# A change to a kernel

A Trainium2 kernel in raw Bass. Each change is traced through the code before it is run; then its result is given, and at the end why.

## The inputs

From the reference program:

~~~python
D_MODEL = 1024
BATCH = 1
SEQ = 1024
DEPTH = 1
N_MIXERS = 2
MLSTM_HEADS = 4
MLSTM_DK = 128
MLSTM_DV = D_MODEL // MLSTM_HEADS
MLSTM_CHUNK = 128
QK_WIDTH = MLSTM_HEADS * MLSTM_DK
V_WIDTH = MLSTM_HEADS * MLSTM_DV
N_GATE_COLS = 4 * MLSTM_HEADS
MLSTM_IN_WIDTH = 2 * QK_WIDTH + 2 * V_WIDTH + N_GATE_COLS
FORGET_BIAS = 3.0
POOL_WINDOWS = (2, 4, 8, 16)
POOL_GROUPS = len(POOL_WINDOWS)
POOL_GROUP_WIDTH = D_MODEL // POOL_GROUPS
D_FF = 4 * D_MODEL
PLE_DIM = 256
N_MLSTM_LAYERS = (DEPTH + N_MIXERS - 1) // N_MIXERS
N_POOL_LAYERS = DEPTH // N_MIXERS
EPS = 1e-6
RWKV_HEADS = 8
RWKV_HEAD_DIM = 64
RWKV_WIDTH = RWKV_HEADS * RWKV_HEAD_DIM
DECAY_LORA = 64
ICLR_LORA = 64
GN_EPS = 64e-5
ATT_HEADS = 8
ATT_HEAD_DIM = 64
ATT_WIDTH = ATT_HEADS * ATT_HEAD_DIM
KV_LATENT = 128
IDX_HEADS = 8
IDX_HEAD_DIM = 64
TOPK_MAX = 256
Q_BLOCK = 128
NUM_BUCKETS = 32
MAX_DISTANCE = 128
NORM_EPS = 1e-6
N_SHIFT = 3 * RWKV_WIDTH + DECAY_LORA + ICLR_LORA
N_IN = sum(COL_SIZES)
def setup_inputs(seed=0):
    out = dict(first_inputs(seed))
    for name, value in second_inputs(seed + 1).items():
        if name != "x":
            out[name + "_2"] = value
    return out
def setup_inputs(seed=0):
    import zlib
    import numpy as np
    out = dict(_drawn_inputs(seed))
    spreads = {}
    factors = {'norm_ple': 8.0,
     'ple_gate_b': 8.0,
     'ada_b_2': 5.023,
     'norm_g_2': 4.541,
     'w2_2': 5.173,
     'a0_2': 2.76,
     'k_k_2': 74.681,
     'k_a_2': 3.061,
     'lnx_g_2': 58.431,
     'lnx_b_2': 200.0,
     'kv_norm_g_2': 8.0,
     'w_uk_2': 4.048,
     'rel_bias_2': 23.42}
    for name, (base, spread) in spreads.items():
        noise = np.random.default_rng([zlib.crc32(name.encode()), seed]).standard_normal(out[name].shape)
        drawn = base * np.exp(spread * noise) if base else spread * noise
        out[name] = __import__('jax').numpy.asarray(drawn.astype(out[name].dtype))
    for name, factor in factors.items():
        out[name] = (out[name] * factor).astype(out[name].dtype)
    return out
~~~

## The kernel

This version passes the check below. Parts that the changes do not touch are left out, as marked.

~~~python
import numpy as np
import concourse.bass as bass
from concourse import mybir
from concourse.alu_op_type import AluOpType as ALU
F32 = mybir.dt.float32
F32R = mybir.dt.float32r
ACT = mybir.ActivationFunctionType
AX = mybir.AxisListType.X
P = 128
T = 1024
D = 1024
HALF = 512
KT = D // P
# ... lines 14 to 34 left out
PARAMS = [("norm_mix", 8), ("norm_mlp", 8), ("norm_ple", 8), ("norm_final", 8), ("head_norm", 8),
          ("ple_gate_b", 8), ("c", 8), ("ada_b", 24), ("norm_g", 8), ("mu", 13), ("w0", 4), ("a0", 4),
          ("k_k", 4), ("k_a", 4), ("r_k", 4), ("lnx_g", 4), ("lnx_b", 4), ("kv_norm", 1),
          ("final_g", 8), ("b_gates", 1)]
# ... lines 39 to 42 left out
CONSTS = [("ident", 128), ("ones", 128), ("head_ones", 128), ("causal", 128), ("mask_fwd", 128),
# ... lines 44 to 55 left out
def constant_tile():
# ... lines 57 to 61 left out
    put("ident", (i == j).astype(np.float32))
    put("ones", np.ones((P, P), np.float32))
    put("head_ones", (i // RL == j // RL).astype(np.float32))
    put("causal", np.where(j <= i, 0.0, FAR).astype(np.float32))
# ... lines 66 to 108 left out
def half(hf):
    return slice(hf * HALF, (hf + 1) * HALF)
class Stream:
    def __init__(self, nc, m, name):
        S = new_semaphore(nc)
# ... lines 114 to 120 left out
    def loads(self, sp, weights, units, others=None):
# ... lines 122 to 135 left out
    def hi(self, act, n, s):
        act.wait_ge(self.loaded[s], (n - s) * 8 + 16)
        act.wait_ge(self.products, n * 2)
        self.nc.scalar.copy(self.m.w_hi[:, s, :], self.m.w_raw[:, s, :]).then_inc(self.hi_ready, 1)
    def his(self, act, units):
        act.wait_ge(self.loaded[0], 16)
        self.nc.scalar.copy(self.m.w_hi[:, 0, :], self.m.w_raw[:, 0, :]).then_inc(self.hi_ready, 1)
# ... lines 143 to 158 left out
    def half_products(self, pe, n, s, hf, tiles):
        m, nc = self.m, self.nc
        for k, (bank, xh, xl, first, final) in enumerate(tiles):
# ... lines 162 to 165 left out
            last = nc.tensor.matmul(out, m.w_lo[:, s, w], m.rounded(xh, half(hf)), start=False, stop=final)
# ... lines 167 to 179 left out
    def drain(self, eng, hf, units, take, credit=2, per_unit=None):
# ... lines 181 to 218 left out
class Units:
    def __init__(self, nc, m, name, halves):
        S = new_semaphore(nc)
# ... lines 222 to 230 left out
    def hi(self, act, n):
        act.wait_ge(self.loaded[n % SLOTS], 16 * (n // SLOTS + 1))
        self.nc.scalar.copy(self.m.hi4[:, n % SLOTS, :], self.m.raw4[:, n % SLOTS, :]).then_inc(self.hi_ready, 1)
# ... lines 234 to 243 left out
    def half_product_at(self, pe, n, bank, hi_at, lo_at, ready=None):
# ... lines 245 to 255 left out
    def half_product(self, pe, n, bank, hf, hi, lo, taken, before, ready=None):
# ... lines 257 to 271 left out
def load_scan_rows(sp, m, d, c, q):
    src = m.d["scan_rows"][q, scan_row(d, c):scan_row(d, c) + MH].rearrange("r t -> (r t)")
    sp.dma_start(m.tmp[:, 2 * q + d, :], src.partition_broadcast(P)).then_inc(m.rows_loaded[q][d], 16)
def scan_mask(nc, m, u):
    d = SCAN_UNITS[u][0]
    mask = m.const("mask_bwd" if d else "mask_fwd").unsqueeze(1).to_broadcast([P, MH, L])
    nc.gpsimd.tensor_tensor(m.tmp[:, 4 + d, :].rearrange("p (h t) -> p h t", h=MH), m.tmp[:, d, :].rearrange("p (h t) -> p h t", h=MH),
                            mask, ALU.add).then_inc(m.masked, 1)
def scan_decays(nc, m, act, u):
# ... lines 281 to 283 left out
    for h in range(MH):
        a = m.tmp[:, 4 + d, h * L:(h + 1) * L]
        ins = nc.scalar.activation(a, a, ACT.Exp, bias=m.gcols[:, 0, r + h:r + h + 1], scale=-1.0)
    ins.then_inc(m.decay_ready, 1)
def mlstm_front(nc, m):
    S = new_semaphore(nc)
    earlier = len(IN_USE)
# ... lines 291 to 310 left out
    gates = m.tmp[0:16, 0:2, :]
    rows = [m.tmp[0:64, n, 0:256] for n in range(8)]
# ... lines 313 to 330 left out
    with nc.Block() as block:
# ... lines 332 to 388 left out
        def _(pe):
            def turn_values(n):
                pe.wait_ge(taken, 2 * n + 2)
                for hf in range(2):
                    if n > V1:
                        pe.wait_ge(v_copied, 2 * (n - V1) + hf - 1)
                    for c in range(4):
                        last = nc.tensor.transpose(m.ps[:, 6 + hf, c * P:(c + 1) * P],
                                                   m.chunk(VSLOT + n % 4, slice(hf * HALF + c * P, hf * HALF + (c + 1) * P)), m.const("ident"))
                    last.then_inc(v_turned, 1)
            def turn_keys(c):
# ... lines 400 to 403 left out
                for h in range(MH):
                    last = nc.tensor.transpose(m.ps[:, 6 + c % 2, h * P:(h + 1) * P],
                                               m.chunk(QK + MH + h, slice(c * L, (c + 1) * L)), m.const("ident"))
                last.then_inc(k_turned, 1)
            def squares_summed(k):
                if k == 1:
                    pe.wait_ge(consts_loaded, 16)
                if 1 <= k < 3:
                    pe.wait_ge(all_added, k)
                    nc.tensor.matmul(m.ps[:, 5 + k, :], m.const("ones"), even[:, half(k - 1)], start=True, stop=True
# ... lines 414 to 425 left out
            for n in range(2, FRONT):
# ... lines 427 to 437 left out
                if n == 11:
                    pe.wait_ge(v_copied, 16)
                    pe.wait_ge(exp_ready, 4)
                    for q, r in enumerate((g, w, em)):
                        nc.tensor.transpose(m.ps[:, 6, 64 * q:64 * q + 64], r, m.const("ident")[0:64, 0:64]
                                            ).then_inc(turned, 1)
        @block.scalar
        def _(act):
            def rounded_x(k):
                act.wait_ge(x_loaded[k], 16)
                nc.scalar.mul(m.rounded(XF + k), m.chunk(XR + k), m.par("norm_mix", k)).then_inc(x_hi, 1)
# ... lines 449 to 454 left out
            nc.scalar.copy(m.gcols[:, 0, 0:1], m.chunk(QK, slice(0, 1)))
# ... lines 456 to 468 left out
            for n in range(2, FRONT):
# ... lines 470 to 485 left out
                if V1 <= v < K1:
                    for hf in range(2):
                        act.wait_ge(v_turned, 2 * (v - V1) + hf + 1)
                        h, part = divmod(v - V1, 2)
                        nc.scalar.copy(m.values[:, 4 * hf:4 * hf + 4, h, part * P:(part + 1) * P],
# ... lines 491 to 495 left out
                if n >= Q1:
                    c = 2 * (n - Q1) + 1
                    act.wait_ge(k_turned, c + 1)
                    nc.scalar.copy(m.ktok(c), m.ps[:, 6 + c % 2, :]).then_inc(k_copied[1], 1)
# ... lines 500 to 614 left out
def mlstm_scan(nc, m):
# ... lines 616 to 618 left out
    mxb = [m.tmp[:, d, :] for d in range(2)]
    qi = [m.tmp[:, 2 + d, :] for d in range(2)]
    arg = [m.tmp[:, 4 + d, :] for d in range(2)]
    prob = [m.tmp[:, 6 + d, :] for d in range(2)]
# ... lines 623 to 627 left out
    S = new_semaphore(nc)
    earlier = len(IN_USE)
# ... lines 630 to 650 left out
    with nc.Block() as block:
# ... lines 652 to 670 left out
        def _(pool):
            for u, (d, c, s) in enumerate(units):
# ... lines 673 to 683 left out
        def _(act):
            def take_heads(u):
                d, c, _ = units[u]
                act.wait_ge(den_ready, u + 1)
                for h in range(MH):
                    nc.scalar.mul(head_sum(c, h), num_bank(h), den[:, MH * d + h:MH * d + h + 1]).then_inc(first_taken, 1)
            for u, (d, c, s) in enumerate(units):
# ... lines 691 to 694 left out
                if s < NC - 1:
                    for h in range(MH):
                        r = scan_row(d, c) + h
                        ins = nc.scalar.mul(wv[d][:, h, :], m.values[:, c, h, :], m.gcols[:, 1, r:r + 1])
# ... lines 699 to 706 left out
            for k in range(OG_EARLY):
                nc.scalar.mul(m.rounded(OX + k), m.chunk(ORAW + k), m.par("norm_mix", k)).then_inc(m.o_hi, 1)
        @block.tensor
        def _(pe):
# ... lines 711 to 726 left out
            for u, (d, c, s) in enumerate(units):
# ... lines 728 to 749 left out
        def _(dve):
# ... lines 751 to 790 left out
            for u, (d, c, s) in enumerate(units):
# ... lines 792 to 827 left out
class Mlp:
    def __init__(self, nc, m, x_loaded):
        S = new_semaphore(nc)
# ... lines 831 to 877 left out
    def c12(self, o):
        return self.m.tmp[:, 2 + o, :]
# ... lines 880 to 925 left out
def block_one_tail(nc, m):
    S = new_semaphore(nc)
# ... lines 928 to 966 left out
    R = [m.tmp[:, hf, :] for hf in range(2)]
    sq = [m.tmp[:, 2 + q, :] for q in range(2)]
    sq4 = [m.tmp[:, q, :] for q in (2, 3, 6, 7)]
    S1 = [m.tmp[:, 4 + hf, :] for hf in range(2)]
    S2 = [m.tmp[:, 6 + hf, :] for hf in range(2)]
    acc = [m.tmp[:, 6 + q, :] for q in range(2)]
# ... lines 973 to 978 left out
    ckv_r = [m.tmp[:, 2 + hf, :] for hf in range(2)]
# ... lines 980 to 992 left out
    with nc.Block() as block:
        @block.sync
        def _(sp):
# ... lines 996 to 1004 left out
            def after_attention_unit(i):
# ... lines 1006 to 1017 left out
                elif i == 10:
                    sp.wait_ge(bias_stored, 16)
                    sp.dma_start(m.d["bias_copies"], m.d["bias_rows"].unsqueeze(1).to_broadcast([AH, P, NDIST])
# ... lines 1021 to 1108 left out
        def _(pe):
# ... lines 1110 to 1113 left out
            def token_sums(bank, tile):
                return nc.tensor.matmul(m.ps[:, bank, :], m.const("ones"), tile, start=True, stop=True)
            def turn_heads(f):
                for hf in range(2):
# ... lines 1118 to 1121 left out
                    for c in range(4):
                        last = nc.tensor.transpose(m.ps[:, 4 + q % 4, c * P:(c + 1) * P],
                                                   m.chunk(HS + 4 * hf + c, slice(f * P, (f + 1) * P)), m.const("ident"))
# ... lines 1125 to 1132 left out
            def ada_columns(f):
                pe.wait_ge(ada_added, 8 * f)
                pe.wait_ge(mlp.taken, taken_before(f) + 2 * PAIRS + 1)
                for c in range(2):
                    for t in range(4):
                        ins = nc.tensor.matmul(m.ps[:, PAIRS, 4 * c + t:4 * c + t + 1], acc[c][:, t * P:(t + 1) * P],
                                               m.const("ones")[:, 0:1], start=True, stop=True)
                ins.then_inc(ada_turned, 1)
            def block_sum(tile, t, col):
                return nc.tensor.matmul(m.ps[:, 6, col:col + 1], tile[:, t * P:(t + 1) * P], m.const("ones")[:, 0:1],
                                        start=True, stop=True)
            def block_spread(bank, stat, t, col):
                return nc.tensor.matmul(m.ps[:, bank, t * P:(t + 1) * P], stat[:, col:col + 1].to_broadcast([P, P]),
                                        m.const("ident"), start=True, stop=True)
# ... lines 1147 to 1193 left out
            def mlp_product(s):
# ... lines 1195 to 1198 left out
                for k in range(4):
# ... lines 1200 to 1203 left out
                    nc.tensor.matmul(out, mlp.ring_hi(s)[:, w], mlp.hi(f, i, k), start=first, stop=False, skip_group_check=onto)
                    nc.tensor.matmul(out, mlp.ring_hi(s)[:, w], mlp.lo(f, i, k), start=False, stop=False, skip_group_check=onto)
                    last = nc.tensor.matmul(out, mlp.ring_lo(s)[:, w], mlp.hi(f, i, k), start=False, stop=(k == 3), skip_group_check=onto)
                last.then_inc(mlp.products, 1)
            for s in range(MP):
                f, i, o = where(s)
                if s == 3:
                    pe.wait_ge(h_gated, 2 * KT)
                    for hf in range(2):
                        pe.wait_ge(x_added, 2 * KT - 3 + hf)
                        token_sums(6 + hf, S1[hf]).then_inc(summed, 1)
# ... lines 1215 to 1231 left out
            def gate_sums(k):
# ... lines 1233 to 1237 left out
                for t in (2 * (k % 2), 2 * (k % 2) + 1):
                    ins = block_sum(S1[h], t, 4 * h + t)
# ... lines 1240 to 1249 left out
            def join_sums(hf):
                def issue(k):
# ... lines 1252 to 1254 left out
                    if k < 4:
                        block_sum(S2[hf], k, k)
                        ins = block_sum(S1[hf], k, 4 + k)
# ... lines 1258 to 1287 left out
            def turn(bank, chunk, hf, done):
                for t in range(4):
                    last = nc.tensor.transpose(m.ps[:, bank, t * P:(t + 1) * P],
                                               m.chunk(chunk, slice(hf * HALF + t * P, hf * HALF + (t + 1) * P)), m.const("ident"))
# ... lines 1292 to 1303 left out
            def after_unit(i):
                hf, u = divmod(i, NA)
                if u == 2:
                    pe.wait_ge(ckv_squared, hf + 1)
                    nc.tensor.matmul(m.ps[:, 4, :], m.const("ones"), ckv_r[hf], start=True, stop=True).then_inc(ckv_summed, 1)
# ... lines 1309 to 1330 left out
        def _(act):
            def make_and_square(j):
# ... lines 1333 to 1336 left out
                nc.scalar.mul(m.chunk(*to), x, m.par("norm_mlp", k)).then_inc(mlp.x_made, 1)
                if 2 <= k:
                    act.wait_ge(x_added, 2 * k + hf - 3)
                nc.scalar.activation(sq[hf] if k else S1[hf], x, ACT.Square).then_inc(x_squared, 1)
            def weights_hi(s):
# ... lines 1342 to 1354 left out
                nc.scalar.copy(mlp.ring_hi(s), mlp.weights_raw(s)).then_inc(mlp.w_hi, 1)
            def operand_hi(t):
# ... lines 1357 to 1375 left out
                nc.scalar.copy(mlp.hi(f, i, o), mlp.raw(f, i, o)).then_inc(mlp.op_hi, 1)
# ... lines 1377 to 1385 left out
            def keep_bank(f, i, o):
# ... lines 1387 to 1399 left out
                nc.scalar.copy(to, bank).then_inc(mlp.copied, 1)
            def second_input(e):
# ... lines 1402 to 1410 left out
                nc.scalar.mul(m.rounded(*n2_place(k, hf)[0]), x, m.par("norm_ple", k)).then_inc(n2_hi, 1)
            def second_square(e):
# ... lines 1413 to 1419 left out
                nc.scalar.activation(S1[hf] if e in (0, 4) else sq4[e % 4], m.chunk(TX + k, half(hf)), ACT.Square).then_inc(x2_squared, 1)
# ... lines 1421 to 1435 left out
            def rounded_heads(f):
                for hf in range(2):
                    act.wait_ge(h_gated, 2 * f + hf + 1)
                    nc.scalar.copy(m.rounded(GH_T + f, half(hf)), m.chunk(GL_T + f, half(hf))).then_inc(g_hi, 1)
            for k in range(OG_EARLY, KT):
                nc.scalar.mul(m.rounded(OX + k), m.chunk(ORAW + k), m.par("norm_mix", k)).then_inc(o_hi, 1)
# ... lines 1442 to 1508 left out
            def squares(i):
# ... lines 1510 to 1514 left out
                nc.scalar.activation(sq[0] if u else S1[hf], x, ACT.Square).then_inc(x3_squared, 1)
# ... lines 1516 to 1522 left out
            def take_absorbed(hf, h):
# ... lines 1524 to 1526 left out
                nc.scalar.mul(m.chunk(QABS + h, half(hf)), m.ps[:, 6, :], 0.125).then_inc(qabs_emptied[0], 1)
            def join_copies(hf):
                for q, tile in enumerate((S2[hf], S1[hf])):
                    act.wait_ge(j_spread, 2 * hf + q + 1)
                    nc.scalar.copy(tile, m.ps[:, 7 - q, :]).then_inc(j_copied, 1)
# ... lines 1532 to 1535 left out
            nc.scalar.copy(m.rounded(PWH, n=2), m.chunk(PW, n=2)).then_inc(p_hi, 1)
            nc.scalar.copy(m.rounded(PHI, n=2), m.chunk(PR, n=2)).then_inc(p_hi, 1)
# ... lines 1538 to 1552 left out
            for i in range(2 * NA):
# ... lines 1554 to 1569 left out
                if i == 8:
                    act.wait_ge(bias_ready, 1)
                    nc.scalar.copy(brow, m.ps[0:AH, 5, 0:NDIST]).then_inc(bias_copied, 1)
# ... lines 1573 to 1577 left out
        def _(pool):
            def add_square(j, before, squared, added):
                k, hf = divmod(j - before, 2)
                if k:
                    pool.wait_ge(squared, 2 * k + hf + 1)
                    nc.gpsimd.tensor_tensor(S1[hf], S1[hf], sq[hf], ALU.add).then_inc(added, 1)
# ... lines 1584 to 1589 left out
            def add_second_square(e):
                k, hf = X2_ORDER[e]
                if e not in (0, 4):
# ... lines 1593 to 1595 left out
                    nc.gpsimd.tensor_tensor(S1[hf], S1[hf], sq4[e % 4], ALU.add).then_inc(x2_added, 1)
# ... lines 1597 to 1626 left out
            def add_square_of_second_half(i):
                u = i - KT
                if u > 0:
                    pool.wait_ge(x3_squared, 2 * i + 1)
                    pool.wait_ge(s1_added, KT - 1 + u - 1)
                    nc.gpsimd.tensor_tensor(S1[1], S1[1], sq[0], ALU.add).then_inc(s1_added, 1)
# ... lines 1633 to 1660 left out
        def _(dve):
# ... lines 1662 to 1807 left out
            for n in range(W0):
# ... lines 1809 to 1820 left out
                if n in (2, 3):
                    for c in range(4 * n - 8, 4 * n - 4):
                        hc = m.chunk(HS + c).rearrange("p (h v) -> p h v", h=MH)
                        nc.vector.tensor_tensor(hc, hc, ss[:, c * MH:(c + 1) * MH].unsqueeze(2).to_broadcast([P, MH, DV]),
# ... lines 1825 to 1934 left out
            def add_square(u):
                if u:
# ... lines 1937 to 1939 left out
                    nc.vector.tensor_tensor(S1[0], S1[0], sq[0], ALU.add).then_inc(s1_added, 1)
# ... lines 1941 to 1960 left out
            def residual(hf, k):
# ... lines 1962 to 1964 left out
                nc.vector.scalar_tensor_tensor(x, x, m.par("norm_final", k), S1[hf], ALU.mult, ALU.mult).then_inc(res_ready, 1)
# ... lines 1966 to 2053 left out
def select_and_project(nc, m):
    S = new_semaphore(nc)
# ... lines 2056 to 2080 left out
    S1 = m.xtra[:, 0:T + 1]
# ... lines 2082 to 2093 left out
    with nc.Block() as block:
# ... lines 2095 to 2136 left out
        def _(pool):
            def mix(n):
# ... lines 2139 to 2141 left out
                nc.gpsimd.tensor_tensor(dst, dst, S1[:, 0:T], ALU.add).then_inc(shifted, 1)
# ... lines 2143 to 2184 left out
        def _(pe):
# ... lines 2186 to 2194 left out
            def head_sums(done):
                for hf in range(2):
                    nc.tensor.matmul(m.ps[:, 4 + hf, :], m.const("head_ones"), X[:, half(hf)], start=True, stop=True
# ... lines 2198 to 2231 left out
        def _(act):
            def drain_mixed(j):
# ... lines 2234 to 2242 left out
                nc.scalar.mul(dst[:, half(hf)], m.ps[:, j % 4, :], rest_mu[:, unit:unit + 1]).then_inc(mixed_raw, 1)
                nc.scalar.mul(S1[:, 1 + hf * HALF:1 + (hf + 1) * HALF], m.ps[:, j % 4, :], m.par("mu", unit)).then_inc(taken, 1)
            def drain_plain(j):
# ... lines 2246 to 2249 left out
                nc.scalar.activation(m.tmp[:, i % 2, :], m.ps[:, j % 4, :], HN_FUNCS[HN_ORDER[n]]).then_inc(taken, 1)
                act.wait_ge(taken, j + 1)
                act.dma_start(m.d["hn_out"][HN_ORDER[n], hf], m.tmp[:, i % 2, :]).then_inc(stored[i % 2], 16)
# ... lines 2253 to 2257 left out
            for i, (b, h) in enumerate(index_units):
# ... lines 2259 to 2266 left out
            for j in range(HALVES):
# ... lines 2268 to 2281 left out
                if p is not None:
# ... lines 2283 to 2285 left out
                    nc.scalar.mul(KK, K, m.par("k_k", p)).then_inc(kk_raw, 1)
# ... lines 2287 to 2311 left out
                if p is not None:
                    act.wait_ge(shifted, key_mix(p) + 1)
                    act.wait_ge(k_ready, p + 1)
                    nc.scalar.mul(X, R, m.par("r_k", p)).then_inc(rr_ready, 1)
# ... lines 2316 to 2318 left out
                    nc.scalar.mul(W, W, -1.0).then_inc(neg_ready, 1)
# ... lines 2320 to 2329 left out
        def _(dve):
# ... lines 2331 to 2347 left out
            for i, (b, h) in enumerate(index_units):
# ... lines 2349 to 2357 left out
                if h == AH - 1:
                    dve.wait_ge(relu_used, i + 1)
                    nc.vector.tensor_tensor(acc[:, n - P:n], acc[:, n - P:n], m.const("causal"), ALU.add).then_inc(masked, 1)
            dve.wait_ge(relu_used, NI)
            nc.vector.memset(S1[:, 0:1], 0.0).then_inc(consts_ready, 1)
# ... lines 2363 to 2390 left out
def sparse_attention(nc, m):
    S = new_semaphore(nc)
# ... lines 2393 to 2419 left out
    with nc.Block() as block:
        @block.sync
        def _(sp):
            for g, dst in enumerate((RK, RV, RB)):
# ... lines 2424 to 2434 left out
        def _(pe):
# ... lines 2436 to 2448 left out
            def turn(u):
# ... lines 2450 to 2453 left out
                for kb in range(b + 1):
                    last = nc.tensor.transpose(m.ps[:, 4 + kb // 4, (kb % 4) * P:(kb % 4 + 1) * P],
                                               s[u % 4][:, kb * P:(kb + 1) * P], m.const("ident"))
                last.then_inc(turned, 1)
            def outputs(k):
# ... lines 2459 to 2478 left out
                for q in range(2):
                    last = nc.tensor.matmul(m.ps[64 * q:64 * q + 64, pair_bank(k), P:2 * P],
                                            recip[k % 2][:, q:q + 1].to_broadcast([P, 64]), m.const("ident"), start=True, stop=True)
# ... lines 2482 to 2494 left out
        def _(act):
# ... lines 2496 to 2501 left out
            def copy_spread(k):
                act.wait_ge(o_ready, k + 1)
                if values_with(k):
                    block_of, half_of = values_with(k)
                    nc.scalar.copy(value_tile(block_of)[:, 256 * half_of:256 * half_of + 256], m.ps[:, pair_bank(k), 256:512]
# ... lines 2507 to 2509 left out
                nc.scalar.copy(spread[k % 2], m.ps[:, pair_bank(k), P:2 * P]).then_inc(spread_copied, 1)
            exp(0)
            act.wait_ge(v_made, 1)
            nc.scalar.copy(value_tile(0), m.ps[:, 6, :]).then_inc(v_taken[0], 1)
            exp(1)
            for u, (b, h) in enumerate(units):
# ... lines 2516 to 2518 left out
                nc.scalar.copy(pt[u % 4][:, 0:P * (b + 1)], m.psflat[:, 4 * HALF:4 * HALF + P * (b + 1)]).then_inc(copied, 1)
# ... lines 2520 to 2525 left out
        def _(pool):
            for b in range(NB):
# ... lines 2528 to 2534 left out
                nc.gpsimd.tensor_tensor(bsel[b % 2][:, :, 256 - w:], bwin[:, :, 256 - w:],
                                        sel[:, n - w:n].unsqueeze(1).to_broadcast([P, AH, w]), ALU.add).then_inc(biased, 1)
        @block.vector
        def _(dve):
            nc.vector.memset(sel0[:, 0:P], 0.0)
            nc.vector.tensor_scalar(sel0[:, P:2 * P], m.const("causal"), -1.0, DROP, ALU.is_lt, ALU.mult).then_inc(sel_ready, 1)
# ... lines 2541 to 2586 left out
def rwkv_scan(nc, m):
    S = new_semaphore(nc)
# ... lines 2589 to 2608 left out
    eye = m.const("eye2")
# ... lines 2610 to 2649 left out
    with nc.Block() as block:
# ... lines 2651 to 2666 left out
        def _(pe):
            def chunk_products(i):
                for par in range(2):
# ... lines 2670 to 2672 left out
                    for p in range(RP):
                        for q, g in enumerate((RB, RK)):
# ... lines 2675 to 2679 left out
            def turn(i):
                A, B = banks(i)
                for par in range(2):
                    pe.wait_ge(mats_masked, 4 * i + par + 1)
                    for p in range(RP):
                        for q, g in enumerate((RB, RK)):
                            last = nc.tensor.matmul(m.ps[tile64(par ^ q), A + par, p * P:(p + 1) * P],
                                                    m.chunk(g + p, chunk_cols(2 * i + par)), m.const("ident"),
# ... lines 2688 to 2844 left out
        def _(pool):
# ... lines 2846 to 2849 left out
            lv = m.const("level0t").unsqueeze(1).to_broadcast([P, RP, RL])
            for i in range(NPAIR):
# ... lines 2852 to 2855 left out
                for n, (par, hh) in enumerate(((0, 0), (0, 1), (1, 0), (1, 1))):
# ... lines 2857 to 2863 left out
                nc.gpsimd.tensor_tensor(invt.rearrange("p (a b) -> p a b", b=RL), x0.rearrange("p (a b) -> p a b", b=RL),
                                        eye.unsqueeze(1).to_broadcast([P, 2 * RP, RL]), ALU.add).then_inc(invt_ready, 1)
# ... lines 2866 to 2874 left out
        def _(act):
# ... lines 2876 to 2879 left out
            def state_output(c):
                act.wait_ge(rs_ready, c + 1)
                nc.scalar.copy(m.chunk(RC, chunk_cols(c), n=RP), by_pair(m.ps[:, 6, 0:256])).then_inc(rs_copied, 1)
            for i in range(NPAIR):
# ... lines 2884 to 2887 left out
                for par in range(2):
                    nc.scalar.copy(m.chunk((RB, RK)[par], slice(i * P, (i + 1) * P), n=RP), by_pair(m.ps[:, A + par, :])
                                   ).then_inc(tok_copied, 1)
                act.wait_ge(turned, 4 * i + 4)
                nc.scalar.copy(ra_tok.rearrange("p (b x) -> p b x", b=2), m.ps[:, B:B + 2, 0:256]).then_inc(tok_copied, 1)
                for par in range(2):
                    k = tile64(1 - par)
                    nc.scalar.copy(all_values(2 * i + par, k), by_head(m.ps[k, B:B + 2, 256:512])).then_inc(tok_copied, 1)
                if i:
                    state_output(2 * i - 1)
                for h in range(2):
                    act.wait_ge(g_ready, 2 * i + h + 1)
                    nc.scalar.copy(g_s[:, 256 * h:256 * h + 256], m.ps[:, rows_bank(i, h), 0:256]).then_inc(g_copied, 1)
                for par in range(2):
                    act.wait_ge(wt_ready, 2 * i + par + 1)
                    nc.scalar.copy(wt[:, i % 2, par, :, :], by_pair(m.ps[:, B + par, 0:256])).then_inc(wt_copied, 1)
                if i < 4:
                    act.wait_ge(attn_gated, i + 1)
                    nc.scalar.copy(m.rounded(YB_HI + i), m.chunk(YB + i)).then_inc(attn_hi, 1)
                for h in range(2):
                    act.wait_ge(uv_ready, 2 * i + h + 1)
                    nc.scalar.copy(uv[:, i % 2, 256 * h:256 * h + 256], m.ps[:, rows_bank(i, h), 0:256]).then_inc(uv_copied, 1)
# ... lines 2910 to 2912 left out
        def _(dve):
# ... lines 2914 to 2917 left out
            def mask_products(i):
                ra = m.const("mask_ra").unsqueeze(1).to_broadcast([P, RP, P])
                for n, (par, hh) in enumerate(((0, 0), (0, 1), (1, 0), (1, 1))):
# ... lines 2921 to 2923 left out
            def first_inverse(i):
                for h in range(2):
                    dve.wait_ge(y1, 2 * LEVELS * i + h + 1)
                    nc.vector.tensor_tensor(by_head(inv[:, 256 * h:256 * h + 256]), by_head(m.ps[:, rows_bank(i, h), 0:256]),
                                            eye.unsqueeze(1).to_broadcast([P, RP, RL]), ALU.add).then_inc(first_rows, 1)
            def mask_level(i, l, h):
                lv = blocks(m.const("levels")[:, l * RL:(l + 1) * RL], l, 0).unsqueeze(1).to_broadcast([P, RP, RL >> (l + 1), 1 << l])
# ... lines 2931 to 2960 left out
            def add_state_and_output(c):
# ... lines 2962 to 2964 left out
                nc.vector.tensor_tensor(st, st, m.pl[:, :, c:c + 1].to_broadcast([P, RP, RL]), ALU.mult
# ... lines 2966 to 2991 left out
F_GA, F_X, F_Z, F_BONUS, F_HI = 0, 8, 12, 8, 20
# ... lines 2993 to 3005 left out
def finish_outputs(nc, m, out):
    S = new_semaphore(nc)
# ... lines 3008 to 3013 left out
    meaned, centred, squared, summed, var, rooted = [S("gn_" + x) for x in ("mean", "centred", "squared", "summed", "var", "rooted")]
    inverse, normed, bonus_ready, gn_sum, gn_gated = S("gn_inverse"), S("gn_normed"), S("bonus_biased"), S("gn_bonus_added"), S("gn_gated")
    y_hi, y_lo = S("rwkv_hi"), S("rwkv_lo")
    taken, merged, m_hi, m_lo = S("finish_bank_taken"), S("merged"), S("merged_hi"), S("merged_lo")
    o_squared, o_added, o_summed, o_var, o_rooted = S("out_squared"), S("out_square_added"), S("out_summed"), S("out_variance"), S("out_rooted")
    o_inverse, o_scaled, o_stored = S("out_inverse"), S("out_scaled"), S("out_stored")
    gsq = [m.chunk(F_GA + n // 2, half(n % 2)) for n in range(N)]
# ... lines 3021 to 3027 stand in the diff
    def pair_product(pe, j, n, out_chunk, hf, hi, lo, ready=None, tiles=range(4)):
        s, nn = n % SLOTS, out_chunk % 2
        if 0 in tiles:
            pe.wait_ge(st.lo_ready, n + 1)
            if j >= 8:
                pe.wait_ge(taken, j - 7)
            else:
# ... lines 3035 to 3045 left out
    with nc.Block() as block:
        @block.sync
        def _(sp):
# ... lines 3049 to 3055 left out
            sp.wait_ge(summed, N)
            for k in range(KT):
                load_projected(sp, m, 21 + k, F_GA + k, ga_loaded[k])
            for n in range(SLOTS, 2 * PASS):
                st.load(sp, n, finish_weights(m, n))
            sp.wait_ge(gn_gated, N)
            for k in range(KT):
# ... lines 3063 to 3072 stand in the diff
            for n, (p, hf) in enumerate(unit):
                nc.tensor.matmul(m.ps[:, n, :], m.const("head_ones"), rwkv(p, hf), start=True, stop=True).then_inc(meaned, 1)
            for n in range(N):
                pe.wait_ge(squared, n + 1)
                nc.tensor.matmul(m.ps[:, n, :], m.const("head_ones"), gsq[n], start=True, stop=True).then_inc(summed, 1)
            for c in range(KT):
                for hf in range(2):
                    j = 2 * c + hf
                    pair_product(pe, j, c // 2, c, hf, YB_HI, YB_LO)
            for tiles in (range(3), range(3, 4)):
                for c in range(2):
                    for hf in range(2):
                        pair_product(pe, JA + 2 * c + hf, PASS, c, hf, F_HI, RC,
                                     (lambda k: pe.wait_ge(y_lo, 2 * k + hf + 1)) if c == 0 else None, tiles)
# ... lines 3087 to 3104 stand in the diff
                    last = nc.tensor.matmul(m.ps[:, 6 + hf, t * P:(t + 1) * P], stat[hf][:, t:t + 1].to_broadcast([P, P]),
                                            m.const("ident"), start=True, stop=True)
                last.then_inc(o_spread, 1)
            for i in range(2 * KT):
                hf, u = divmod(i, KT)
                n, j = 2 * PASS + i, JO + i
                pe.wait_ge(st.lo_ready, n + 1)
                pe.wait_ge(taken, j - 3 if i >= 4 else j - 7)
                for k in range(KT):
                    if i == 0 or i == KT:
                        pe.wait_ge(m_lo, 2 * k + hf + 1)
                    w, o, s = slice(k * P, (k + 1) * P), m.ps[:, j % 4, :], n % SLOTS
                    hi, lo = MERGED_HI[k], GB_AT[k]
# ... lines 3118 to 3130 stand in the diff
            def bonus_bias(p):
                act.wait_ge(bonus_loaded[p], 32)
                b = m.chunk(F_BONUS + p)
                nc.scalar.activation(b, b, ACT.Identity, bias=m.par("lnx_b", p)).then_inc(bonus_ready, 1)
            def rounded_rwkv(n):
                p, hf = unit[n]
                act.wait_ge(gn_gated, n + 1)
                nc.scalar.copy(m.rounded(F_HI + p, half(hf)), rwkv(p, hf)).then_inc(y_hi, 1)
            def rounded_merged(c):
                for hf in range(2):
                    act.wait_ge(merged, 2 * c + hf + 1)
                    nc.scalar.copy(m.rounded(MERGED_HI[c], half(hf)), m.chunk(GB_AT[c], half(hf))).then_inc(m_hi, 1)
            def square_out(i):
# ... lines 3144 to 3146 left out
                if u and before:
                    act.wait_ge(o_added, before)
                nc.scalar.activation(osq[u % 2] if u else S1[hf], m.chunk(F_X + u, half(hf)), ACT.Square).then_inc(o_squared, 1)
            def last_root(hf):
                act.wait_ge(o_var, hf + 1)
                nc.scalar.activation(stat[hf], stat[hf], ACT.Sqrt).then_inc(o_rooted, 1)
            st.hi(act, 0)
            for n, (p, hf) in enumerate(unit):
# ... lines 3155 to 3174 left out
                    st.hi(act, 2 * PASS + c - 4)
            rounded_merged(KT - 1)
            st.hi(act, 2 * PASS + 2)
            st.hi(act, 2 * PASS + 3)
            for i in range(2 * KT):
                if i + 4 < 2 * KT:
                    st.hi(act, 2 * PASS + i + 4)
# ... lines 3182 to 3188 stand in the diff
                p, hf = unit[n]
                pool.wait_ge(normed, n + 1)
                pool.wait_ge(bonus_ready, p + 1)
                nc.gpsimd.tensor_tensor(rwkv(p, hf), rwkv(p, hf), m.chunk(F_BONUS + p, half(hf)), ALU.add).then_inc(gn_sum, 1)
            def gate_rwkv(n):
                p, hf = unit[n]
                pool.wait_ge(gn_sum, n + 1)
                if n == 0:
                    pool.wait_ge(z_loaded, 64)
                nc.gpsimd.tensor_tensor(rwkv(p, hf), rwkv(p, hf), m.chunk(F_Z + p, half(hf)), ALU.mult).then_inc(gn_gated, 1)
            def add_merged(c):
                for hf in range(2):
                    pool.wait_ge(taken, JA + 2 * c + hf + 1)
                    g = m.chunk(GB_AT[c], half(hf))
# ... lines 3203 to 3209 stand in the diff
                    nc.gpsimd.tensor_tensor(S1[hf], S1[hf], osq[u % 2], ALU.add).then_inc(o_added, 1)
            st.lo(pool, 0)
            st.lo(pool, 1)
            st.lo(pool, 2)
            st.lo(pool, 3)
            for n in range(N):
                add_bonus(n)
# ... lines 3217 to 3223 left out
                    add_merged(c - 1)
                if c in (4, 5):
                    st.lo(pool, 2 * PASS + c - 4)
            add_merged(KT - 1)
            st.lo(pool, 2 * PASS + 2)
            st.lo(pool, 2 * PASS + 3)
            for i in range(2 * KT):
# ... lines 3231 to 3236 stand in the diff
                c, hf = divmod(j, 2)
                g = m.chunk(GB_AT[c], half(hf))
                dve.wait_ge(st.products, j + 1)
                nc.vector.tensor_tensor(g, m.ps[:, j % 8, :], g, ALU.mult).then_inc(taken, 1)
            def rest_of_rwkv(n):
                p, hf = unit[n]
                dve.wait_ge(y_hi, n + 1)
# ... lines 3244 to 3251 left out
            for n, (p, hf) in enumerate(unit):
# ... lines 3253 to 3259 left out
            for n, (p, hf) in enumerate(unit):
# ... lines 3261 to 3286 left out
            def last_variance(hf):
                dve.wait_ge(o_summed, hf + 1)
                nc.vector.tensor_scalar(stat[hf], m.ps[:, 4 + hf, 0:4], 1.0 / D, EPS, ALU.mult, ALU.add).then_inc(o_var, 1)
            def last_inverse(hf):
                dve.wait_ge(o_rooted, hf + 1)
                nc.vector.reciprocal(stat[hf], stat[hf]).then_inc(o_inverse, 1)
            def scaled(hf, k):
                x = m.chunk(F_X + k, half(hf))
                dve.wait_ge(o_spread, hf + 1)
                nc.vector.scalar_tensor_tensor(x, x, m.par("final_g", k), m.ps[:, 6 + hf, :], ALU.mult, ALU.mult).then_inc(o_scaled, 1)
            for i in range(2 * KT):
                hf, u = divmod(i, KT)
                j = JO + i
                x = m.chunk(F_X + u, half(hf))
# ... lines 3301 to 3303 left out
                nc.vector.scalar_tensor_tensor(x, m.ps[:, j % 4, :], m.mod[:, 16 + u:17 + u], x, ALU.mult, ALU.add).then_inc(taken, 1)
                if i == KT + 1:
                    last_variance(0)
                if i == KT + 2:
                    last_inverse(0)
                if i > KT + 3:
                    for k in range(2 * (i - KT - 4), 2 * (i - KT - 3)):
# ... lines 3311 to 3317 stand in the diff
          ("w_pgate", (8, P, 1024)), ("w_ple", (8, P, 256)), ("w_ada", (KT, P, 3 * D)),
          ("w_att", (10, P, 1024)), ("w_hn", (HN_UNITS, P, 1024)), ("w_pab", (2, PASS, P, 1024)),
          ("w_o", (8, P, 1024)), ("w_ukT", (P, 4, P)), ("w_uv", (P, 512)), ("w_lora", (RP, P, 2 * P)),
          ("rel_bias", (32, AH))]
SCRATCH = [("gates", (4, NC, MH, L)), ("ends", (64, 2)), ("mprev", (64,)), ("scan_rows", (2, 64, L)),
           ("decay", (64,)), ("bias_rows", (AH, NDIST)), ("bias_copies", (AH, P, NDIST)), ("bonus", (8, P, HALF)), ("residual", (KT, P, T)),
           ("hn_out", (HN_UNITS, 2, P, HALF)), ("scan_in", (5 * RP, P, T)),
           ("mlp_hi", (TURNS, P, 2, T)), ("mlp_lo", (TURNS, P, 2, T))]
def build(nc, stop=None):
# ... lines 3327 to 3347 left out
        def chunk(c, cols=slice(None), rows=slice(None), n=None, plus=None):
            store, k = stores[c // 8], c % 8
            if n is not None:
                return store[rows, k:k + n, cols]
            return store[rows, k if plus is None else plus + k, cols]
        return chunk
    m.chunk, m.rounded = view(regions), view(regions_r)
    m.tmp = sb("tmp", [P, 8, HALF])
    m.xtra = sb("xtra", [P, 3 * HALF])
    m.rmix = m.xtra[:, 0:T]
    m.params = sb("par", [P, NPARAM])
# ... lines 3359 to 3364 left out
    m.ps = nc.alloc_psum_tensor("ps", [P, 8, HALF], F32)
# ... lines 3366 to 3368 left out
    m.tflat = m.tmp[:].rearrange("p a b -> p (a b)")
# ... lines 3370 to 3375 left out
    m.const = lambda name: m.consts[:, CCOL[name]:CCOL[name] + dict(CONSTS)[name]]
    m.par = lambda name, k: m.params[:, PCOL[name] + k:PCOL[name] + k + 1]
# ... lines 3378 to 3401 left out
def layout(inp):
# ... lines 3403 to 3413 left out
    src = {"norm_mix": "norm_mix", "norm_mlp": "norm_mlp", "norm_ple": "norm_ple", "norm_final": "norm_final",
           "head_norm": "mlstm_head_norm", "ple_gate_b": "ple_gate_b", "c": "c_2", "ada_b": "ada_b_2",
           "norm_g": "norm_g_2", "mu": "shift_mu_2", "w0": "w0_2", "a0": "a0_2", "k_k": "k_k_2", "k_a": "k_a_2",
           "r_k": "r_k_2", "lnx_g": "lnx_g_2", "lnx_b": "lnx_b_2", "kv_norm": "kv_norm_g_2", "final_g": "final_g_2"}
    par = np.zeros((P, NPARAM), np.float32)
# ... lines 3419 to 3456 left out
~~~

## The check

Each version is built for the chip and then run in the instruction-level simulator with its race detector on. The run must end, and the outputs must be finite and agree with the reference within bounds. A version can fail by a data race, a semaphore race, a deadlock, NaN or inf, wrong values, a read of memory that it has not written, or a refusal by the build. The simulator fills memory that was never written with NaN and refuses most reads of bytes that still belong to an earlier tile. The race detector takes semaphore waits and drains, with what follows from them, as order. Queue order serves between TensorE's matmuls and transposes, except in the row-tile case below; on another engine it does not order a compute instruction's write after an earlier compute instruction's read, whatever the distance. It also counts as data races, when nothing orders them, two engines on one PSUM bank and 32-partition quadrant, reads included; two matmuls from different row tiles of one tiling mode into one bank and quadrant; and two Pool instructions in which different Q7 cores both read or both write the same 16 partitions, the cores being counted from each operand's start partition. A wait on an engine's compute instruction covers its earlier compute instructions. Most reads of SBUF or PSUM bytes last written under another tensor's name are refused, padding included.

## Change 1, to the kernel above

~~~diff
--- before.py
+++ after.py
@@ -3021,7 +3021,8 @@
     rt = [m.tmp[:, n, :] for n in range(N)]
     osq = [m.tmp[:, q, :] for q in range(2)]
     S1 = [m.tmp[:, 2 + hf, :] for hf in range(2)]
-    o_spread = S("out_spread")
+    o_spread, o_spread_copied, o_gained, o_scaled_too = S("out_spread"), S("out_spread_copied"), S("out_gained"), S("out_scaled_by_pool")
+    factors, POOL_TILES = m.tmp[:, 4, :], (0, 1)
     stat = [m.gcols[:, 2, 4 * hf:4 * hf + 4] for hf in range(2)]
     def rwkv(p, hf):
         return m.chunk(RC + p, half(hf))
@@ -3063,10 +3064,15 @@
                 sp.dma_start(m.chunk(F_X + k), m.d["residual"][k]).then_inc(x_loaded[k], 16)
             for n in range(2 * PASS, st.units):
                 st.load(sp, n, finish_weights(m, n))
-            for hf in range(2):
-                for k in range(KT):
-                    sp.wait_ge(o_scaled, hf * KT + k + 1)
-                    sp.dma_start(out[k][:, half(hf)], m.chunk(F_X + k, half(hf))).then_inc(o_stored, 16)
+            for k in range(KT):
+                sp.wait_ge(o_scaled, k + 1)
+                sp.dma_start(out[k][:, half(0)], m.chunk(F_X + k, half(0))).then_inc(o_stored, 16)
+            for n, k in enumerate((2, 3, 4, 0, 5, 6, 1, 7)):
+                if k in POOL_TILES:
+                    sp.wait_ge(o_scaled_too, k + 1)
+                else:
+                    sp.wait_ge(o_scaled, KT + k - 1)
+                sp.dma_start(out[k][:, half(1)], m.chunk(F_X + k, half(1))).then_inc(o_stored, 16)
             sp.wait_ge(o_stored, 16 * 2 * KT)
         @block.tensor
         def _(pe):
@@ -3087,18 +3093,27 @@
             for c in range(2, KT):
                 for hf in range(2):
                     pair_product(pe, JA + 2 * c + hf, PASS + c // 2, c, hf, F_HI, RC)
-            def last_sums(hf):
-                pe.wait_ge(o_added, KT - 1 if hf == 0 else 2 * KT - 3)
-                if hf:
-                    pe.wait_ge(o_squared, 2 * KT)
+            def first_sums():
+                pe.wait_ge(o_added, KT - 1)
                 for t in range(4):
-                    w = slice(t * P, (t + 1) * P)
-                    last = nc.tensor.matmul(m.ps[:, 4 + hf, t:t + 1], S1[hf][:, w], m.const("ones")[:, 0:1],
-                                            start=True, stop=(hf == 0))
-                    if hf:
-                        last = nc.tensor.matmul(m.ps[:, 4 + hf, t:t + 1], osq[1][:, w], m.const("ones")[:, 0:1],
-                                                start=False, stop=True)
+                    last = nc.tensor.matmul(m.ps[:, 4, t:t + 1], S1[0][:, t * P:(t + 1) * P], m.const("ones")[:, 0:1],
+                                            start=True, stop=True)
                 last.then_inc(o_summed, 1)
+            def sums_onto(tile, final):
+                for t in range(4):
+                    last = nc.tensor.matmul(m.ps[:, 5, t:t + 1], tile[:, t * P:(t + 1) * P], m.const("ones")[:, 0:1],
+                                            start=False, stop=final, skip_group_check=True)
+                if final:
+                    last.then_inc(o_summed, 1)
+            def second_sums(k):
+                if k == 1:
+                    nc.tensor.matmul(m.ps[:, 5, 0:4], m.const("ident"), m.const("causal")[:, 0:1].to_broadcast([P, 4]),
+                                     start=True, stop=False, skip_group_check=True)
+                    pe.wait_ge(o_added, 2 * KT - 4)
+                    sums_onto(S1[1], False)
+                if k == 6:
+                    pe.wait_ge(o_squared, 2 * KT - 1)
+                    sums_onto(osq[0], False)
             def last_spread(hf):
                 pe.wait_ge(o_inverse, hf + 1)
                 for t in range(4):
@@ -3118,13 +3133,16 @@
                     nc.tensor.matmul(o, m.hi4[:, s, w], m.rounded(hi, half(hf)), start=(k == 0), stop=False)
                     nc.tensor.matmul(o, m.hi4[:, s, w], m.rounded(lo, half(hf)), start=False, stop=False)
                     last = nc.tensor.matmul(o, m.lo4[:, s, w], m.rounded(hi, half(hf)), start=False, stop=(k == KT - 1))
+                    if i == 2 * KT - 1:
+                        second_sums(k)
                 last.then_inc(st.products, 1)
                 if i == KT + 1:
                     pe.wait_ge(taken, JO)
-                    last_sums(0)
+                    first_sums()
                 if i == KT + 3:
                     last_spread(0)
-            last_sums(1)
+            pe.wait_ge(o_squared, 2 * KT)
+            sums_onto(osq[1], True)
             last_spread(1)
         @block.scalar
         def _(act):
@@ -3182,7 +3200,12 @@
                 square_out(i)
                 if i == KT + 1:
                     last_root(0)
+                if i >= KT + 3 and i - KT - 3 in POOL_TILES:
+                    k = i - KT - 3
+                    nc.scalar.mul(m.chunk(F_X + k, half(1)), m.chunk(F_X + k, half(1)), m.par("final_g", k)).then_inc(o_gained, 1)
             last_root(1)
+            act.wait_ge(o_spread, 2)
+            nc.scalar.copy(factors, m.ps[:, 7, :]).then_inc(o_spread_copied, 1)
         @block.gpsimd
         def _(pool):
             def add_bonus(n):
@@ -3203,7 +3226,7 @@
                     nc.gpsimd.tensor_tensor(g, g, m.chunk(F_GA + c, half(hf)), ALU.add).then_inc(merged, 1)
             def add_square(i):
                 hf, u = divmod(i, KT)
-                if u and i < 2 * KT - 1:
+                if u and i < 2 * KT - 2:
                     pool.wait_ge(o_squared, i + 1)
                     if u > 1:
                         pool.wait_ge(o_added, (KT - 1) * hf + u - 1)
@@ -3231,6 +3254,11 @@
                 if i + 4 < 2 * KT:
                     st.lo(pool, 2 * PASS + i + 4)
                 add_square(i)
+            pool.wait_ge(o_spread_copied, 1)
+            for k in POOL_TILES:
+                x = m.chunk(F_X + k, half(1))
+                pool.wait_ge(o_gained, k + 1)
+                nc.gpsimd.tensor_tensor(x, x, factors, ALU.mult).then_inc(o_scaled_too, 1)
         @block.vector
         def _(dve):
             def take_attention(j):
@@ -3311,7 +3339,7 @@
                         scaled(0, k)
             last_variance(1)
             last_inverse(1)
-            for k in range(KT):
+            for k in range(len(POOL_TILES), KT):
                 scaled(1, k)
 INPUTS = [("xT", (KT, P, T)), ("pT", (2, P, T)), ("params", (P, NPARAM)), ("consts", (P, NCONST)),
           ("hot", (32, NDIST)), ("w_in", (25, P, 1024)), ("w_out", (8, P, 1024)), ("w_mlp", (64, P, 1024)),
~~~

### Trace

1. The hunks in order (KT = 8, so 2*KT = 16).
- Declarations: new semaphores `o_spread_copied`, `o_gained`, `o_scaled_too`; `factors = m.tmp[:, 4, :]`, shape [128, 512]; `POOL_TILES = (0, 1)`.
- SP: half-1 stores go in the order 2,3,4,0,5,6,1,7 and wait on `o_scaled_too` or `o_scaled`.
- PE: `last_sums` splits into `first_sums` (bank 4) and `sums_onto`/`second_sums` (bank 5, columns 0:4), opened by a seeding matmul of `ident` against `causal[:, 0:1]`.
- PE loop: `second_sums(k)` runs inside i = 15; the last `sums_onto(osq[1], True)` follows a wait on `o_squared` 16.
- ACT: in-place multiplies of `F_X + k`, half 1, by `final_g`; then a copy of `m.ps[:, 7, :]` into `factors`.
- Pool `add_square`: i = 14 no longer adds.
- Pool tail: multiplies tiles 0 and 1 of half 1 by `factors`.
- DVE: `scaled(1, k)` for k = 2..7 only.

2. Store counts. Do the SP waits match the increments? DVE gives `o_scaled` 8 for half 0: i = 12..15 run k in `range(2*(i-12), 2*(i-11))`, that is 0..7. Half 1 gives k = 2 the value 9 and k = 7 the value 14. SP waits `KT + k - 1`: 9 for k = 2, 11 for k = 4, 14 for k = 7. These agree. `o_scaled_too` reaches 1 and 2 for k = 0 and 1, waited as `k + 1`. Sixteen stores give 256 = `16 * 2 * KT`.

3. `o_added`. Half 0 adds at u = 1..7, giving 7; `first_sums` waits for `KT - 1` = 7. Half 1 now adds at i = 9..13, five adds, total 12. `second_sums(1)` waits `2 * KT - 4` = 12, which is reachable. The add at i = 13 needs `o_squared` 14, which rests on product i = 13, issued before i = 15 on PE. No cycle there.

The lines that form `before` in `square_out` (3144 to 3146) are left out. The old total was 13. `osq[1]` at i = 15 was last read by the add of i = 13, count 12, so the printed reuse pattern needs no more than 12; whether `before` asks for more is not shown.

4. The seed and the bank-5 sum. `put("causal", np.where(j <= i, 0.0, FAR))` makes column 0 zero for every row if j is the column index, which the use `acc[:, n - P:n] + causal` supports; the lines defining i and j are left out. The seed with `start=True` writes zeros to columns 0:4 on all 128 partitions. The Trainium skill, page "PSUM — Partial Sum Buffer", states that such a matmul clears the written bits of the bank and sets those of its own columns, and later matmuls without the flag add where the bit is set. So the three `sums_onto` calls add S1[1] (u = 0..5), `osq[0]` (u = 6, i = 14) and `osq[1]` (u = 7, i = 15). All eight squares appear once. The interleaved projection group writes bank `j % 4`, never bank 5, so its bits are untouched.

5. Reads by these sums. `osq[0]` is read after `o_squared >= 15`, the square of i = 14. That square needs product i = 14, already issued, so the wait at k = 6 can be met. `osq[1]` is read after 16. No later writer of `osq` is printed. The earlier reader of bank 5 is a `taken` step before `JO`; `pe.wait_ge(taken, JO)` at i = 9 precedes the seed. `last_variance(1)` reads bank 5 after `o_summed` 2, set by the final matmul.

6. The ACT multiplies. The condition holds at i = 11 (k = 0) and i = 12 (k = 1). Tile `F_X + 0`, half 1, was written by DVE at i = 8 and read by `nc.scalar.activation(... m.chunk(F_X + u, half(hf)), ACT.Square).then_inc(o_squared, 1)` at i = 8; tile 1 likewise at i = 9. The multiply writes the same bytes and carries no wait of its own. Is the write ordered after that read on ACT? Queue order does not serve. The chain would be `act.wait_ge(o_added, before)` in `square_out(11)`: square 11 overwrites `osq[1]`, read by the add of i = 9, and that add waited `o_squared >= 10`, which covers the squares of i = 8 and 9. With `before` at 8 or more both multiplies are covered. The value of `before` is left out, so this place stays open but is probably ordered.

7. Pool tail. It waits `o_spread_copied` 1 and `o_gained` k + 1, so both operands are written first. All operands are SBUF and start at partition 0, so each Q7 core keeps its own 16 partitions. `factors` is under the name `tmp`, written by the ACT copy before Pool reads it. The earlier users of `rt[4]` belong to the group norm; their lines are left out, and the copy follows `o_spread` 2, far downstream of `gn_gated`.

8. Bank 7. `last_spread(1)` writes `m.ps[:, 6 + hf, ...]` = bank 7 and raises `o_spread` to 2. Two engines now wait on that one value.
- ACT: `act.wait_ge(o_spread, 2)`, then `nc.scalar.copy(factors, m.ps[:, 7, :])`, all 128 partitions.
- DVE: `scaled(1, 2)` has `dve.wait_ge(o_spread, hf + 1)` = 2, then `scalar_tensor_tensor(..., m.ps[:, 6 + hf, :], ...)`, bank 7, all 128 partitions; k = 3..7 repeat it.

Does anything order the ACT read against the DVE reads? `scaled` is printed whole, and its only wait is `o_spread`. DVE's last wait on ACT is `o_rooted` 2 in `last_inverse(1)`, raised by `last_root(1)`, which comes before the copy. `o_spread_copied` is waited on by Pool alone. In the other direction, ACT never waits on `o_scaled` before the copy, and `o_spread` 2 precedes both reads. So neither access follows the other. The check counts two engines on one PSUM bank and quadrant as a race, reads included, and the Trainium skill, page "PSUM — Partial Sum Buffer", reports a collision for a ScalarE read against a VectorE read. All four quadrants of bank 7 are shared.

9. Build legality. The seed uses a broadcast moving operand [128, 4] in fp32 and an output of four columns inside one bank; the stationary operand is `ident`. The ACT copy reads fp32 PSUM into SBUF, and Pool touches no PSUM. No allocation grows; three semaphores are added, and the total in use cannot be formed from the printed lines.

10. Weighing. The printed counts agree and the sums are complete. The open points are the unseen `before` and the semaphore total; both are only possible faults. The unordered pair of reads on bank 7, ACT's copy into `factors` against DVE's `scaled(1, k)`, follows from printed lines and holds on every schedule, since both are released by `o_spread` 2. The forecast is a failure by data race, a PSUM bank conflict on bank 7.

Verdict before the run: it fails with a data race (chance of passing: 4 in 100).

### Result

The version failed with a data race.

~~~text
PsumBankConflict: PSUM bank conflict (core 0): Activation READ(ps) and the earlier DVE READ(ps) both use PSUM bank 7, partitions 0-31, and nothing orders them: the earlier instruction is DVE instruction #2485 and engine Activation is only synchronized with DVE instructions through #2479.
Prior Instruction I-26930 : DVE TensorScalarPtr wait:S[out_spread]>=2 out=[dt.float32@region1_set+7680:[[8192, 128], [1, 512]]] in=[dt.float32@region1_set+7680:[[8192, 128], [1, 512]], dt.float32@par_set+137:[[139, 128], [1, 1]], dt.float32@ps_set+3584:[[4096, 128], [1, 512]]] op0=AluOpType.mult reverse0=False op1=AluOpType.mult reverse1=False apply_transpose=False is_tensor_scalar_addr=False is_scalar_tensor_tensor=True is_tensor_tensor_scan=False negate_second_output=False  update:S[out_scaled]++1
Current Instruction I-26505 : ACT TensorCopy wait:S[out_spread]>=2 out=[dt.float32@tmp_set+2048:[[4096, 128], [1, 512]]] in=[dt.float32@ps_set+3584:[[4096, 128], [1, 512]]]  update:S[out_spread_copied]++1
  Fi
~~~

## Trying a fix

Step 8 found it. The message, cut after "Fi", pairs ACT's copy into `tmp_set+2048` (`factors`) with DVE #2485, `scaled(1, 7)`; both read bank 7 behind `out_spread` 2. ACT's order reaches only DVE #2479. DVE must wait for `o_spread_copied`, which keeps Pool's early release.

~~~diff
--- before.py
+++ after.py
@@ -3340,4 +3340,5 @@
             last_variance(1)
             last_inverse(1)
+            dve.wait_ge(o_spread_copied, 1)
             for k in range(len(POOL_TILES), KT):
                 scaled(1, k)
~~~

`o_spread_copied` rises when the copy completes, so all six DVE reads of bank 7 follow ACT's read. No cycle arises: the copy needs only `o_spread` 2, which rests on `last_inverse(1)`, issued before the new wait. No count or allocation changes. Remaining risks are the left-out `before`, on which the order of the in-place `final_g` multiplies after the squares may rest, and the left-out last readers of `m.tmp[:, 4, :]`; both are likely covered. Chance of passing: 88 in 100.

The patched version passed the check.

The pass confirms that one wait on `o_spread_copied` orders ACT's read of bank 7 before DVE's six reads, and that the check finds no further fault behind it; the patched version was not run on a chip. It cures the fault and keeps every part of the change. DVE's half-1 reads of bank 7 now start only after the copy; spreading the copy's factors into another free bank would remove the need for that wait. The forecast's remarks on `before` and the last readers of `m.tmp[:, 4, :]` were guesses at left-out lines.

## Why change 1 failed

The rule comes from the Trainium skill, page "PSUM — Partial Sum Buffer": two engines on one bank and quadrant at the same time collide, read against read included. The change leaves `scaled` as it was; before it, DVE was the only printed reader of bank 7 after the last spread. On a chip the page reports a `PSUM_COLLISION` status and wrong data for colliding readers, so overlap would do harm (not run on a chip).

The trace in hindsight. Step 8 decided it, and it holds. Steps 3 and 6 left `before` open; steps 4 and 7 leaned on left-out lines (the index definitions, the users of `rt[4]`). The patched version keeps the seed, the shortened `add_square` and the multiplies of both tiles in `POOL_TILES`, so its pass closes these doubts in the simulator, as it does the semaphore total of step 9.

To carry over. When a change adds a ScalarE or VectorE read of a PSUM bank, list every other engine's access to that bank and look for what orders each against the new read; a semaphore value that releases both orders neither. Two accesses to one bank and quadrant by different engines, reads included, need an order that follows from waits, or separate banks or quadrants.
